# A change to a kernel

A Trainium2 kernel in raw Bass for eight cores. Each change is traced through the code before it is run; then its result is given, and at the end why.

## The inputs

From the reference program:

~~~python
D_MODEL = 1024
BATCH = 8
SEQ = 4096
DEPTH = 1
HEAD_DIM = 64
MIX_WIDTH = D_MODEL
ATTN_WIDTH = MIX_WIDTH // 2
SGU_WIDTH = MIX_WIDTH - ATTN_WIDTH
N_Q_HEADS = ATTN_WIDTH // HEAD_DIM
N_KV_HEADS = 2
Q_PER_KV = N_Q_HEADS // N_KV_HEADS
KV_WIDTH = N_KV_HEADS * HEAD_DIM
N_SGU_HEADS = 8
SGU_HEAD_DIM = SGU_WIDTH // N_SGU_HEADS
WINDOW = 128
BLOCK = 128
CHUNK = 128
NORM_EPS = 1e-5
NEG_INF = -1e30
SPLIT_SIZES = (ATTN_WIDTH, KV_WIDTH, KV_WIDTH, ATTN_WIDTH, SGU_WIDTH, SGU_WIDTH, SGU_WIDTH)
IN_WIDTH = sum(SPLIT_SIZES)
kernel_name = "hybrid_swa_sink_gmlp_parallel_heads"
def setup_inputs(seed: int = 0) -> dict:
    key = jax.random.key(seed)
    ks = jax.random.split(key, 12)
    f32 = jnp.float32
    x = jax.random.normal(ks[0], (BATCH, SEQ, D_MODEL), f32)
    norm_g = 1.0 + 0.02 * jax.random.normal(ks[1], (DEPTH, D_MODEL), f32)
    w_in = jax.random.normal(ks[2], (DEPTH, D_MODEL, IN_WIDTH), f32) * D_MODEL ** -0.5
    b_in = 0.02 * jax.random.normal(ks[3], (DEPTH, IN_WIDTH), f32)
    attn_sinks = 0.5 * jax.random.normal(ks[4], (DEPTH, N_Q_HEADS), f32)
    sgu_ln_g = 1.0 + 0.02 * jax.random.normal(ks[5], (DEPTH, SGU_WIDTH), f32)
    sgu_ln_b = 0.02 * jax.random.normal(ks[6], (DEPTH, SGU_WIDTH), f32)
    sgu_w = jax.random.normal(ks[7], (DEPTH, N_SGU_HEADS, CHUNK, CHUNK), f32) * CHUNK ** -0.5
    sgu_b = 1.0 + 0.02 * jax.random.normal(ks[8], (DEPTH, N_SGU_HEADS, CHUNK), f32)
    w_out = jax.random.normal(ks[9], (DEPTH, MIX_WIDTH, D_MODEL), f32) * MIX_WIDTH ** -0.5
    b_out = 0.02 * jax.random.normal(ks[10], (DEPTH, D_MODEL), f32)
    final_norm_g = 1.0 + 0.02 * jax.random.normal(ks[11], (D_MODEL,), f32)
    return {"x": x, "norm_g": norm_g, "w_in": w_in, "b_in": b_in,
            "attn_sinks": attn_sinks, "sgu_ln_g": sgu_ln_g, "sgu_ln_b": sgu_ln_b,
            "sgu_w": sgu_w, "sgu_b": sgu_b, "w_out": w_out, "b_out": b_out,
            "final_norm_g": final_norm_g}
~~~

## The kernel

This version passes the check below. Parts that the changes do not touch are left out, as marked.

~~~python
from contextlib import ExitStack
import numpy as np
import ml_dtypes
import concourse.bass as bass
import concourse.mybir as mybir
from concourse.bass_utils import run_bass_kernel_spmd
F32 = mybir.dt.float32
BF16 = mybir.dt.bfloat16
AF = mybir.ActivationFunctionType
ALU = mybir.AluOpType
D = 1024
T = 4096
NCORES = 8
NT = T // 128
NS = T // 512
INW = 2816
EPS = 1e-5
NCB = 22
CB_Q, CB_K, CB_V, CB_U, CB_VS, CB_ZS, CB_ZA = 0, 4, 5, 6, 10, 14, 18
FM = [0, 1, 2, 3, 4, 6, 7, 8, 9, 14, 15, 16, 17, 18, 19, 20, 21]
PA_G, PA_BIAS, PA_ID, PA_W = 0, 8, 25, 89
PB_SINK, PB_LNB, PB_LNG, PB_BV, PB_MZ, PB_MT, PB_MC, PB_W = 0, 4, 8, 12, 140, 204, 236, 300
PH_GELU, PH_SILU, PH_EXP = 0, 1, 2
PH_FUNC = (AF.Gelu, AF.Silu, AF.Exp)
LAT = 0.10
LAT_PE = 0.18
LAT_DMA = 1.6
DMA_US_PER_KB = 1.024 / 310.0
TABLE_US = 1.5
MODE_US = 0.10
ZERO = (12, 3, 3, 3)
TIE = 0.2
class Bank:
    def __init__(self, cls, size=1):
        self.cls, self.size = cls, size
        self.at = None
        self.users = []
        self.left = 0
class Op:
    __slots__ = ("alts", "deps", "alloc", "uses", "prio", "phase", "gate", "mode", "dsem", "kb", "n", "left", "outs",
                 "eng", "fn", "fin", "index", "dval", "nready", "final", "after", "port", "lat")
    def __init__(self):
        self.outs = []
        self.fin = None
        self.final = False
class Graph:
    def __init__(self):
        self.ops = []
        self.lw = {}
        self.rd = {}
    def op(self, eng, fn, reads=(), writes=(), cost=0.1, prio=0.0, alloc=(), uses=(), phase=None, gate=None, mode=None,
           dsem=None, kb=0, final=False, after=(), port=False, lat=LAT_DMA):
        o = Op()
        o.port, o.lat = port, lat
        o.alts = eng if isinstance(eng, dict) else {eng: (cost, fn)}
        deps = {}
        for k in reads:
            if k in self.lw:
                deps[id(self.lw[k])] = self.lw[k]
        for k in writes:
            if k in self.lw:
                deps[id(self.lw[k])] = self.lw[k]
            for r in self.rd.get(k, ()):
                deps[id(r)] = r
        for b in uses:
            w = b.users[0]
            deps[id(w)] = w
        o.deps = list(deps.values())
        o.after = tuple(after)
        o.alloc, o.uses = tuple(alloc), tuple(uses)
        for b in o.alloc:
            b.users.append(o)
        for b in o.uses:
            b.users.append(o)
        o.prio, o.phase, o.gate, o.mode, o.dsem, o.kb = prio, phase, gate, mode, dsem, kb
        o.n = len(self.ops)
        o.final = final
        for k in reads:
            self.rd.setdefault(k, []).append(o)
        for k in writes:
            self.lw[k] = o
            self.rd[k] = []
        self.ops.append(o)
        return o
class Scheduler:
    ENGS = ("pe", "act", "dve", "pool", "sp")
    CAPS = {"S": 4, "V": 2, "P": 4}
    PLACES = {"S": (0,), "V": (4, 6), "P": (6, 7, 5, 4)}
    def __init__(self, graph, warm, warmed):
        self.g, self.warm, self.warmed = graph, warm, warmed
    def run(self):
# ... lines 92 to 112 left out
        mode = [None]
        port = [0.0, None]
        def now_ready(o):
            t = 0.0
            for d in o.deps:
                e = d.eng
                lat = 0.0 if (e == "pe" and "pe" in o.alts) else LAT_PE if e == "pe" else LAT
                t = max(t, d.fin + lat)
            o.nready = t
            for e in o.alts:
                avail[e].append(o)
        def shares(o, e):
            return e == "pool" and o.dsem is None and o.alts[e][0] > 0.6 or e == "dve" and o.port
        def pick_banks(o):
            t, got, taken = 0.0, [], set()
# ... lines 128 to 149 left out
        while done < len(ops):
            best = None
            cp = phases[cur[0]] if cur[0] < len(phases) else 1 << 30
            for e in self.ENGS:
                eb = None
                for o in avail[e]:
# ... lines 156 to 168 left out
                    if shares(o, e):
                        est = max(est, port[0])
                    if len(o.alts) > 1:
                        mine = est + o.alts[e][0]
                        if any(max(free[x], o.nready, port[0] if shares(o, x) else 0.0) + c < mine - 1e-9 for x, (c, _) in o.alts.items() if x != e):
                            continue
                    key = (est, o.prio, o.n)
# ... lines 176 to 185 left out
            if e == "pe":
                if mode[0] != o.mode:
                    cost += MODE_US
                mode[0] = o.mode
            o.eng, o.fn = e, fn
            free[e] = est + cost
            if shares(o, e):
                if port[1] is not None and port[1].eng != e and port[1] not in o.deps:
                    o.deps.append(port[1])
                port[0], port[1] = est + cost, o
            if o.dsem is not None:
                start = max(dma_free[0], est + cost + 0.5)
                dma_free[0] = start + o.kb * DMA_US_PER_KB
                o.fin = dma_free[0] + o.lat
            else:
# ... lines 201 to 219 left out
            if o.phase is not None:
                phase_left[o.phase] -= 1
                while cur[0] < len(phases) and phase_left[phases[cur[0]]] == 0:
                    cur[0] += 1
                    if cur[0] < len(phases):
                        w = Op()
                        w.alts, w.deps, w.alloc, w.uses, w.dsem, w.phase = {}, [self.warmed], (), (), None, None
                        self.warmed = w
                        w.eng, w.fn = "act", self.warm(PH_FUNC[phases[cur[0]] % 3])
                        w.fin = free["act"] = free["act"] + TABLE_US
                        order["act"].append(w)
            done += 1
            for x in o.outs:
# ... lines 233 to 237 left out
def emit(nc, order, eng_sem):
    dcount = {}
    merged = {"pe": order["pe"], "act": order["act"], "dve": order["dve"], "pool": order["pool"], "sp": order["sp"]}
    for e, ops in merged.items():
        k = 0
        for o in ops:
            if o.dsem is not None:
                dcount[id(o.dsem)] = dcount.get(id(o.dsem), 0) + 16
                o.dval = dcount[id(o.dsem)]
            else:
                k += 1
                o.index = k
    def program(e):
        seen = {}
        items = []
        for o in merged[e]:
            need = {}
            for d in o.deps:
                if d.eng == "pe" and e == "pe":
                    continue
                sem, val = (d.dsem, d.dval) if d.dsem is not None else (eng_sem[d.eng], d.index)
                if seen.get(id(sem), 0) >= val:
                    continue
                if need.get(id(sem), (None, 0))[1] < val:
                    need[id(sem)] = (sem, val)
            for sem, val in need.values():
                seen[id(sem)] = val
            inc = (o.dsem, 16) if o.dsem is not None else (eng_sem[e], 1)
            items.append((o.fn, list(need.values()), inc))
        return items
    progs = {e: program(e) for e in merged}
    finals = {}
    for e in merged:
        for o in merged[e]:
            if o.final:
                finals[id(o.dsem)] = (o.dsem, max(o.dval, finals.get(id(o.dsem), (None, 0))[1]))
    def run(engine, items):
        for fn, waits, inc in items:
            for sem, val in waits:
                engine.wait_ge(sem, val)
            fn(engine).then_inc(inc[0], inc[1])
    def sync(e):
        run(e, progs["sp"])
        for sem, val in finals.values():
            e.wait_ge(sem, val)
    with nc.Block() as block:
        block.tensor(lambda e: run(e, progs["pe"]))
        block.scalar(lambda e: run(e, progs["act"]))
        block.vector(lambda e: run(e, progs["dve"]))
        block.gpsimd(lambda e: run(e, progs["pool"]))
        block.sync(sync)
def build_program():
    nc = bass.Bass("TRN2", target_bir_lowering=False)
    def din(name, shape, dt=F32):
        return nc.dram_tensor(name, list(shape), dt, kind="ExternalInput").ap()
# ... lines 293 to 302 left out
    out_d = nc.dram_tensor("out", [T, D], F32, kind="ExternalOutput").ap()
    with ExitStack() as es:
        def sb(name, shape, dt):
            return es.enter_context(nc.sbuf_tensor(name, list(shape), dt))
        def sem(name):
            return es.enter_context(nc.semaphore(name))
# ... lines 309 to 312 left out
        xa = sb("xa", [128, 4, D], F32)
        xe = sb("xe", [128, 4, D], F32)
        xn = sb("xn", [128, 4, D], BF16)
        xT = sb("xT", [128, 2, 8, 512], BF16)
        qT = sb("qT", [128, 2, 4, 512], BF16)
        kT = sb("kT", [128, 12, 128], BF16)
        v_r = sb("v_r", [128, 12, 128], BF16)
        zaT = sb("zaT", [128, 4, 512], BF16)
        uT = sb("uT", [128, 4, 512], BF16)
        zsT = sb("zsT", [128, 4, 512], BF16)
        vs_f = sb("vs_f", [128, 4, 512], F32)
        vln = sb("vln", [128, 4, 512], BF16)
        PT = sb("PT", [128, 2, 2, 768], BF16)
        msk = sb("msk", [128, 2, 768], BF16)
        LR = sb("LR", [128, 2, 512], F32)
        mixT = sb("mixT", [128, 2, 8, 512], BF16)
        sgt = sb("sgt", [128, 2, 512], F32)
        raw = xn[:].rearrange("p a b -> p (a b)").bitcast(F32).rearrange("p (c t) -> p c t", c=4)
        junk = sb("junk", [128, D], BF16)
        ones64 = sb("ones64", [128, 64], BF16)
        esink = sb("esink", [128, 4], F32)
        bvs = sb("bvs_sb", [128, 512], F32)
        WT = sb("WT_bf", [128, 8, 128], BF16)
        Cmat = sb("Cmat", [128, 4, 128], F32)
        pa = sb("pack_a_sb", [128, PA_W], F32)
        pb = sb("pack_b_sb", [128, PB_W], F32)
        gcol, bias_fm = pa[:, PA_G:PA_G + 8], pa[:, PA_BIAS:PA_BIAS + 17]
        ident = pa[:, PA_ID:PA_W].bitcast(BF16)
        lnb, lng = pb[:, PB_LNB:PB_LNB + 4], pb[:, PB_LNG:PB_LNG + 4]
        bv_bc = pb[:, PB_BV:PB_BV + 128]
        mz, mt, mc = (pb[:, a:b].bitcast(BF16) for a, b in ((PB_MZ, PB_MT), (PB_MT, PB_MC), (PB_MC, PB_W)))
        bout = sb("bout_sb", [128, D], F32)
        gf = sb("gf_sb", [128, D], F32)
        nh = sb("neghalf", [128, 4], F32)
        dmy = sb("dmy", [128, 2], F32)
        st_ss = sb("st_ss", [128, 2, 4], F32)
        st_ms = sb("st_ms", [128, 2, 4], F32)
        st_rs = sb("st_rs", [128, 2, 4], F32)
        st_bn = sb("st_bn", [128, 4, 6], F32)
        st_mv = sb("st_mv", [128, 4, 2], F32)
        st_ve = sb("st_ve", [128, 4], F32)
        st_lr = sb("st_lr", [128, 4], F32)
        st_fs = sb("st_fs", [128, 4], F32)
        st_fm = sb("st_fm", [128, 4], F32)
        st_fr = sb("st_fr", [128, 4], F32)
        pp = es.enter_context(nc.psum_tensor("pp", [128, 8, 512], F32))
        def bank(h):
            return pp[:, h.at, :]
        def banks(h):
            return pp[:, h.at:h.at + h.size, :]
        eng_sem = {e: sem("s_" + e) for e in ("pe", "act", "dve", "pool")}
        d_xa = [sem(f"d_xa{i}") for i in range(4)]
        d_xe = [sem(f"d_xe{i}") for i in range(4)]
        d_st = [sem(f"d_st{i}") for i in range(4)]
        d_wo = [sem(f"d_wo{i}") for i in range(8)]
        d_tr = [sem(f"d_tr{i}") for i in range(4)]
        G = Graph()
        d_once = []
        def load_const(key, dst, src, eng="act", kb=64, prio=0.0, after=()):
            s = sem(f"d_c{len(d_once)}")
            d_once.append(s)
            G.op(eng, lambda e: e.dma_start(out=dst, in_=src), writes=[key] if isinstance(key, str) else key, cost=0.5,
                 dsem=s, kb=kb, prio=prio, after=after)
        def warm(func):
            return lambda e: e.activation(out=dmy[:, 1:2], in_=dmy[:, 0:1], func=func)
        def load_xa(st, tt):
            after = [w_op[13 + 2 * tt]] if st == 1 else ()
            G.op("act" if st == 0 and tt % 2 else "sp", lambda e: e.dma_start(out=xa[:, tt, :], in_=x_d[(4 * st + tt) * 128:(4 * st + tt + 1) * 128, :]),
                 writes=[("xa", tt)], cost=0.5, dsem=d_xa[tt], kb=512, prio=st - 1.5 + 0.01 * tt if st else -9.5, after=after)
        for tt in range(4):
            load_xa(0, tt)
        load_const(["c_gcol", "c_ident", "c_biasfm"], pa[:], pa_d, eng="act", kb=48, prio=-9.6)
        G.op("dve", lambda e: e.memset(vln[:, 0, :], 0.0), writes=["warm0"], cost=0.2, prio=-9)
        G.op("pool", lambda e: e.memset(nh[:], -0.5), writes=["nh"], prio=-9)
        G.op("pool", lambda e: e.memset(dmy[:], 1.0), writes=["dmy"], prio=-9)
        G.op("pool", lambda e: e.memset(ones64[:], 1.0), writes=["ones64"], prio=-9)
        warmed = G.op("act", warm(AF.Gelu), reads=["dmy"], writes=["dmy1"], cost=1.5, prio=-9)
        mix32 = mixT[:].bitcast(F32).rearrange("p a b c -> p (a b c)")
        w_op = {}
        def load_w(cb):
            i = cb % 8
            if i < 4:
                stage, key, s = xe[:, i, :], [("xe", i, 0), ("xe", i, 1)], d_xe[i]
            else:
                stage, key, s = mix32[:, (i - 4) * D:(i - 3) * D], [("mst", i - 4)], d_st[i - 4]
            o = G.op("sp", lambda e: e.dma_start(out=stage, in_=win_d[cb]), reads=[] if cb else [("xa", 1)], writes=key, cost=0.5, dsem=s, kb=512,
                     prio=-1.4 + 0.01 * cb, after=[w_op[cb - 1]] if cb else ())
            w_op[cb] = o
            if cb in FM:
                dst = w_fm[:, FM.index(cb), :, :]
            elif cb == CB_V:
                dst = w_v[:]
            else:
                dst = w_vs[:, :, (cb - CB_VS) * 128:(cb - CB_VS + 1) * 128]
            src = stage.rearrange("p (k c) -> p k c", k=8)
            gb = gcol.unsqueeze(2).to_broadcast([128, 8, 128])
            fn = lambda e: e.tensor_tensor(out=dst, in0=src, in1=gb, op=ALU.mult)
            G.op({"dve": (1.22, fn), "pool": (2.6, fn)}, None, reads=key + ["c_gcol"], writes=[("w", cb)], prio=-1.0 + 0.01 * cb, port=True)
        def square_x(st, tt):
            par = st % 2
            G.op("act", lambda e: e.activation(out=junk[:], in_=xa[:, tt, :], func=AF.Square, accum_out=st_ss[:, par, tt:tt + 1]),
                 reads=[("xa", tt)], writes=["junk", ("ss", par, tt)], cost=1.25, prio=(st - 1.0 if st > 1 else -2.0) + 0.01 * tt + 0.05)
        def rstd_x(st, tts):
            par = st % 2
            a, b = tts[0], tts[-1] + 1
            G.op("pool", lambda e: e.tensor_scalar(out=st_ms[:, par, a:b], in0=st_ss[:, par, a:b], scalar1=1.0 / D, scalar2=EPS,
                                                   op0=ALU.mult, op1=ALU.add),
                 reads=[("ss", par, t) for t in tts], writes=[("ms", par, t) for t in tts], cost=0.19, prio=st - 1.0 if st > 1 else -2.0)
            G.op("pool", lambda e: e.tensor_tensor(out=st_rs[:, par, a:b], in0=st_ms[:, par, a:b], in1=nh[:, 0:b - a], op=ALU.pow),
                 reads=[("ms", par, t) for t in tts] + ["nh"], writes=[("rs", par, t) for t in tts], cost=0.57, prio=st - 1.0 if st > 1 else -2.0)
        def scale_x(st, tt):
            par = st % 2
            fa = lambda e: e.activation(out=xn[:, tt % 4, :], in_=xa[:, tt, :], func=AF.Copy, scale=st_rs[:, par, tt:tt + 1])
            fd = lambda e: e.tensor_scalar(out=xn[:, tt % 4, :], in0=xa[:, tt, :], scalar1=st_rs[:, par, tt:tt + 1], scalar2=None,
                                           op0=ALU.mult)
            G.op({"act": (1.16, fa), "dve": (0.75, fd)}, None, reads=[("xa", tt), ("rs", par, tt)], writes=[("xn", tt % 4)],
                 prio=(st - 0.9 if st > 1 else -2.0) + 0.01 * tt, port=True)
            if st + 1 < NS:
                load_xa(st + 1, tt)
        def xkeys(st, ts):
            return [("xT", st % 2, t) for t in ts]
        def transpose_x(st, tt):
            xb = st % 2
            if st > 1:
                G.op("sp", lambda e: e.dma_start_transpose(out=xT[:, xb, :, tt * 128:(tt + 1) * 128], in_=xn[:, tt % 4, :]),
                     reads=[("xn", tt % 4)], writes=[("xT", xb, tt)], cost=0.5, dsem=d_tr[tt], kb=400, lat=4.0, prio=st - 0.8 + 0.04 * tt)
                return
            h = Bank("P")
            hd = []
            if st == 0:
                hd = [Bank("P")]
                def zero(e):
                    for i in range(ZERO[tt]):
                        ins = e.matmul(bank(hd[0]), lhsT=vln[:, 0, 0:128], rhs=vln[:, 0, :], start=True, stop=True)
                    return ins
                G.op("pe", zero, reads=["warm0"] + ([("tr", tt - 1)] if tt else []), cost=0.43 * ZERO[tt] if tt == 0 else 0.22 * ZERO[tt],
                     alloc=hd, prio=-5, mode="full")
            def tr(e):
                pt = bank(h).bitcast(BF16).rearrange("p (c t) -> p c t", c=8)
                for c in range(8):
                    ins = e.transpose(pt[:, c, :], xn[:, tt % 4, c * 128:(c + 1) * 128], ident)
                return ins
# ... lines 455 to 457 left out
            def ps(h=h):
                return bank(h).bitcast(BF16).rearrange("p (c t) -> p c t", c=8)
            G.op({"dve": (0.68, lambda e: e.tensor_copy(out=out, in_=ps())), "act": (1.06, lambda e: e.activation(out=out, in_=ps(), func=AF.Copy))},
                 None, uses=[h], writes=[("xT", xb, tt)], prio=st - 0.79 + 0.04 * tt if st else -3)
        def fm_group(st, cb, dst, key, func, prio):
            h = Bank("P")
            xb = st % 2
            def mm(e):
                for k in range(8):
                    ins = e.matmul(bank(h), lhsT=w_fm[:, FM.index(cb), k, :], rhs=xT[:, xb, k, :], start=(k == 0), stop=(k == 7))
                return ins
            ph = None if func is None else 3 * st + (PH_GELU if func == AF.Gelu else PH_SILU)
            G.op("pe", mm, reads=xkeys(st, range(4)) + [("w", cb)], cost=1.73, alloc=[h], prio=prio, mode="full", gate=ph)
            bias = bias_fm[:, FM.index(cb):FM.index(cb) + 1]
            if func is None:
                G.op({"dve": (0.745, lambda e: e.tensor_scalar(out=dst, in0=bank(h), scalar1=bias, scalar2=None, op0=ALU.add)),
                      "act": (0.69, lambda e: e.activation(out=dst, in_=bank(h), func=AF.Identity, bias=bias))},
                     None, uses=[h], reads=["c_biasfm"], writes=[key], prio=prio)
            else:
                G.op("act", lambda e: e.activation(out=dst, in_=bank(h), func=func, bias=bias), uses=[h], reads=["c_biasfm"],
                     writes=[key], cost=0.69, prio=prio - 0.3, phase=ph)
        def qkv(st):
# ... lines 480 to 486 left out
            def mmv(e):
                for tt in range(4):
                    for k in range(8):
                        ins = e.matmul(bank(h)[:, tt * 128:(tt + 1) * 128], lhsT=xT[:, xb, k, tt * 128:(tt + 1) * 128],
                                       rhs=w_v[:, k, :], start=(k == 0), stop=(k == 7))
                return ins
            G.op("pe", mmv, reads=xkeys(st, range(4)) + [("w", CB_V)], cost=1.79, alloc=[h], prio=v0 + 0.3, mode="full")
            def vsrc(lo, a, b):
                return bank(h).rearrange("p (a c) -> p a c", a=4)[lo:lo + 64, a:b, :]
            def vop(lo, a, b, slot):
                G.op("dve", lambda e: e.tensor_tensor(out=v_r[lo:lo + 64, slot:slot + b - a, :], in0=vsrc(lo, a, b),
                                                      in1=bv_bc[lo:lo + 64].unsqueeze(1).to_broadcast([64, b - a, 128]), op=ALU.add),
                     uses=[h], reads=["c_bv"], writes=[("v", lo, slot + i) for i in range(b - a)], cost=0.15 + 0.134 * (b - a), prio=v0 + 0.3)
            vop(0, 0, 4, ks)
# ... lines 501 to 505 left out
        def vs_first(hs):
            for c in range(4):
                def mmvs(e, c=c):
                    for tt in range(4):
                        for k in range(8):
                            ins = e.matmul(bank(hs[tt])[:, c * 128:(c + 1) * 128], lhsT=xT[:, 0, k, tt * 128:(tt + 1) * 128],
                                           rhs=w_vs[:, k, c * 128:(c + 1) * 128], start=(k == 0), stop=(k == 7))
                    return ins
                G.op("pe", mmvs, reads=xkeys(0, range(4)) + [("w", CB_VS + c)],
                     writes=[("vs0", t) for t in range(4)], cost=1.8, alloc=hs if c == 0 else (),
                     uses=() if c == 0 else hs, prio=-0.38 + 0.02 * c, mode="full")
        def vs_tile(st, tt, h=None):
            xb, vb = st % 2, (4 * st + tt) % 4
            v0 = st - 0.38 + 0.02 * tt
            if h is None:
                h = Bank("P")
                def mmvs(e):
                    for k in range(8):
                        ins = e.matmul(bank(h), lhsT=xT[:, xb, k, tt * 128:(tt + 1) * 128], rhs=w_vs[:, k, :], start=(k == 0),
                                       stop=(k == 7))
                    return ins
                G.op("pe", mmvs, reads=[("xT", xb, tt)] + [("w", CB_VS + c) for c in range(4)], cost=1.73,
                     alloc=[h], prio=v0, mode="full", gate=3 * st - 1)
            G.op("dve", lambda e: e.tensor_tensor(out=vs_f[:, vb, :], in0=bank(h), in1=bvs[:], op=ALU.add), uses=[h],
                 reads=([("vs0", tt)] if st == 0 else []) + ["c_bvs"], writes=[("vs_f", vb)], cost=0.68, prio=v0 - 0.3)
            G.op("act", lambda e: e.activation(out=vs_f[:, vb, :], in_=vs_f[:, vb, :], func=AF.Gelu), writes=[("vs_f", vb)],
                 cost=0.6, prio=v0 - 0.3, phase=3 * st + PH_GELU)
            G.op("dve", lambda e: e.bn_stats(out=st_bn[:, vb, :], in_=vs_f[:, vb, :]), reads=[("vs_f", vb)], writes=[("bn", vb)],
                 cost=0.69, prio=v0)
            G.op("dve", lambda e: e.bn_aggr(out=st_mv[:, vb, :], in_=st_bn[:, vb, :]), reads=[("bn", vb)], writes=[("mv", vb)],
                 cost=0.18, prio=v0)
            G.op("pool", lambda e: e.tensor_scalar(out=st_ve[:, vb:vb + 1], in0=st_mv[:, vb, 1:2], scalar1=1.0, scalar2=EPS,
                                                   op0=ALU.mult, op1=ALU.add),
                 reads=[("mv", vb)], writes=[("ve", vb)], cost=0.19, prio=v0)
            G.op("pool", lambda e: e.tensor_tensor(out=st_lr[:, vb:vb + 1], in0=st_ve[:, vb:vb + 1], in1=nh[:, 0:1], op=ALU.pow),
                 reads=[("ve", vb), "nh"], writes=[("lr", vb)], cost=0.57, prio=v0)
            G.op("dve", lambda e: e.tensor_scalar(out=vln[:, tt, :], in0=vs_f[:, vb, :], scalar1=st_mv[:, vb, 0:1],
                                                  scalar2=st_lr[:, vb:vb + 1], op0=ALU.subtract, op1=ALU.mult),
                 reads=[("vs_f", vb), ("mv", vb), ("lr", vb)], writes=[("vln", tt)], cost=0.55, prio=v0 + 0.1, port=True)
        def gelu_part(st):
            for c in range(4):
                fm_group(st, CB_U + c, uT[:, c, :], ("uT", c), AF.Gelu, st - 0.46 + 0.02 * c)
            hs = [Bank("P") if st == 0 else None for _ in range(4)]
            if st == 0:
                vs_first(hs)
            for tt in range(4):
                vs_tile(st, tt, hs[tt])
        def silu_part(st):
            for c in range(4):
                fm_group(st, CB_ZS + c, zsT[:, c, :], ("zsT", c), AF.Silu, st - 0.22 + 0.02 * c)
            for c in range(4):
                fm_group(st, CB_ZA + c, zaT[:, c, :], ("zaT", c), AF.Silu, st - 0.14 + 0.02 * c)
        def mix_part(st):
            mb = st % 2
            for jj in range(4):
                h = Bank("P")
                def mmg(e, jj=jj, h=h):
                    for pc in range(4):
                        for hh in range(2):
                            hd = 2 * jj + hh
                            ins = e.matmul(bank(h)[hh * 64:(hh + 1) * 64, pc * 128:(pc + 1) * 128],
                                           lhsT=vln[:, pc, hd * 64:(hd + 1) * 64], rhs=WT[:, hd, :], start=True, stop=True)
                    return ins
                v0 = st - 0.12 + 0.01 * jj
                G.op("pe", mmg, reads=[("vln", pc) for pc in range(4)] + ["WT", ("Cmat", jj)], cost=0.45, alloc=[h], prio=v0 - 5, mode="col")
                sb_ = jj % 2
                G.op("pool", lambda e, jj=jj: e.tensor_tensor(out=uT[:, jj, :], in0=uT[:, jj, :], in1=zsT[:, jj, :], op=ALU.mult),
                     reads=[("uT", jj), ("zsT", jj)], writes=[("uT", jj)], cost=1.27, prio=v0)
                G.op("dve", lambda e, jj=jj, h=h, sb_=sb_: e.scalar_tensor_tensor(
                    out=sgt[:, sb_, :].rearrange("p (c t) -> p c t", c=4), in0=bank(h).rearrange("p (c t) -> p c t", c=4),
                    scalar=lng[:, jj:jj + 1], in1=Cmat[:, jj, :].unsqueeze(1).to_broadcast([128, 4, 128]), op0=ALU.mult, op1=ALU.add),
                    uses=[h], reads=["c_lng", ("Cmat", jj)], writes=[("sgt", sb_)], cost=0.745, prio=v0 - 0.5)
                fn = lambda e, jj=jj, sb_=sb_: e.tensor_tensor(out=mixT[:, mb, 4 + jj, :], in0=sgt[:, sb_, :], in1=uT[:, jj, :], op=ALU.mult)
                G.op({"dve": (0.70, fn), "pool": (1.16, fn)}, None, reads=[("sgt", sb_), ("uT", jj)],
                     writes=[("mixS", mb, jj), ("mst", 2 * mb), ("mst", 2 * mb + 1)], prio=v0, port=True)
        def attention(st, j):
            n = 4 * st + j
# ... lines 583 to 589 left out
            S = Bank("S", 4)
            def mms(e):
                sv = banks(S)
                for q0, cs in ((0, (0, 3)), (1, (3, 4))):
                    for g in range(2):
                        gs = slice(g * 64, (g + 1) * 64)
                        for r, slot in ((0, s1), (1, s0)):
                            if first and r == 1:
                                continue
                            ins = e.matmul(sv[r * 64:(r + 1) * 64, 2 * g + q0, 0:128 * (cs[1] - cs[0])], lhsT=kT[gs, slot, r * 64:(r + 1) * 64],
                                           rhs=qT[gs, qb, cs[0]:cs[1], j * 128:(j + 1) * 128], start=True, stop=True)
                for g in range(2):
                    gs = slice(g * 64, (g + 1) * 64)
                    for r, slot in ((0, s0), (1, s1)):
                        if first and r == 0:
                            continue
                        ins = e.matmul(sv[r * 64:(r + 1) * 64, 2 * g + 1, 128:384], lhsT=kT[gs, slot, r * 64:(r + 1) * 64],
                                       rhs=qT[gs, qb, :, j * 128 + r * 64:j * 128 + r * 64 + 64], start=True, stop=True)
                return ins
            G.op("pe", mms, reads=[("qT", qb, c) for c in range(4)] + [("kT", (n - 1) // 4 % 3), ("kT", n // 4 % 3)], cost=0.45, alloc=[S],
                 prio=v0 - 10, mode="quad", gate=ph)
            if first:
                G.op("dve", lambda e: e.memset(v_r[64:128, s1, :], 0.0), writes=[("v", 64, s1)], prio=-8, cost=0.2)
                G.op("dve", lambda e: e.memset(PT[64:128, p2, :, 0:512], 0.0), writes=[("PT", p2)], prio=-8, cost=0.9)
                def ex(e):
                    e.activation(out=PT[0:64, p2, :, 0:384], in_=banks(S)[0:64, 0::2, 0:384], func=AF.Exp, scale=0.125)
                    e.activation(out=PT[0:64, p2, :, 384:512], in_=banks(S)[0:64, 1::2, 0:128], func=AF.Exp, scale=0.125)
                    return e.activation(out=PT[64:128, p2, :, 512:768], in_=banks(S)[64:128, 1::2, 128:384], func=AF.Exp, scale=0.125)
                def mk(e):
                    e.tensor_tensor(out=PT[0:64, p2, :, 0:512], in0=PT[0:64, p2, :, 0:512], in1=msk[0:64, :, 0:512], op=ALU.mult)
                    return e.tensor_tensor(out=PT[64:128, p2, :, 512:768], in0=PT[64:128, p2, :, 512:768], in1=msk[64:128, :, 512:768], op=ALU.mult)
            else:
                def ex(e):
                    return e.activation(out=PT[:, p2, :, :].rearrange("p g (b c) -> p (g b) c", b=2), in_=banks(S)[:, :, 0:384], func=AF.Exp, scale=0.125)
                def mk(e):
                    return e.tensor_tensor(out=PT[:, p2, :, :], in0=PT[:, p2, :, :], in1=msk[:], op=ALU.mult)
            G.op("act", ex, uses=[S], writes=[("PT", p2)], cost=2.0 if first else 1.47, prio=v0 - 0.5, phase=ph)
            G.op("dve", mk, reads=["msk"], writes=[("PT", p2)], cost=0.96, prio=v0 - 0.5, port=True)
            V = Bank("V", 2)
            def mmpv(e):
                vb = banks(V)
                for half in range(2):
                    hs_ = slice(half * 64, half * 64 + 64)
                    for lhs, c0, st_ in ((v_r, 0, True), (None, 256, False)):
                        for g in range(2):
                            rhs = PT[:, p2, g, 0:512].rearrange("p (c q) -> p c q", c=4)[:, :, hs_]
                            lhsT = ones64[:, :] if lhs is None else v_r[:, s1, g * 64:(g + 1) * 64]
                            ins = e.matmul(vb[g * 64:(g + 1) * 64, half, c0:c0 + 256], lhsT=lhsT, rhs=rhs, start=st_,
                                           stop=first and half == 0, skip_group_check=True)
                for lhs, c0 in ((v_r, 0), (None, 256)):
                    for half, slot in ((0, s0), (1, s2)):
# ... lines 641 to 643 left out
                        for g in range(2):
                            lhsT = ones64[hr, :] if lhs is None else v_r[hr, slot, g * 64:(g + 1) * 64]
                            ins = e.matmul(vb[g * 64:(g + 1) * 64, half, c0:c0 + 256], lhsT=lhsT,
                                           rhs=PT[hr, p2, g, 512:768], start=False, stop=True, skip_group_check=True)
                return ins
            vkeys = [("v", 0, s1), ("v", 64, s2), ("v", 64, s1)] + ([] if first else [("v", 0, s0)])
# ... lines 650 to 652 left out
            def lnop(e):
                for c in range(4):
                    ins = e.activation(out=LR[:, lb, c * 128:(c + 1) * 128].rearrange("p (h q) -> p h q", h=2),
                                       in_=banks(V)[:, :, 256 + c * 64:320 + c * 64], func=AF.Ln, bias=esink[:, c:c + 1])
                return ins
            G.op("act", lnop, uses=[V], reads=["esink"], writes=[("LR", lb)], cost=1.25, prio=v0 - 0.6, phase=ph)
            G.op("act", lambda e: e.activation(out=LR[:, lb, :], in_=LR[:, lb, :], func=AF.Exp, scale=-1.0), reads=[("LR", lb)],
                 writes=[("LR", lb)], cost=0.63, prio=v0 - 0.6, phase=ph)
            if last:
                G.op("dve", lambda e: e.tensor_tensor(out=raw[:, :, j * 128:(j + 1) * 128].rearrange("p c (h q) -> p c h q", h=2),
                                                      in0=banks(V)[:, :, 0:256].rearrange("p h (c q) -> p c h q", c=4),
                                                      in1=LR[:, lb, :].rearrange("p (c h q) -> p c h q", c=4, h=2), op=ALU.mult),
                     uses=[V], reads=[("LR", lb)], writes=[("raw", j)] + [("xn", i) for i in range(4)], cost=0.69, prio=v0 - 0.6)
                return
            G.op("dve", lambda e: e.tensor_tensor(out=LR[:, lb, :].rearrange("p (c h q) -> p c h q", c=4, h=2),
                                                  in0=banks(V)[:, :, 0:256].rearrange("p h (c q) -> p c h q", c=4),
                                                  in1=LR[:, lb, :].rearrange("p (c h q) -> p c h q", c=4, h=2), op=ALU.mult),
                 uses=[V], writes=[("LR", lb)], cost=0.69, prio=v0 - 0.6)
            G.op("pool", lambda e: e.tensor_tensor(out=mixT[:, mb, 0:4, j * 128:(j + 1) * 128],
                                                   in0=LR[:, lb, :].rearrange("p (c q) -> p c q", c=4),
                                                   in1=zaT[:, :, j * 128:(j + 1) * 128], op=ALU.mult),
                 reads=[("LR", lb)] + [("zaT", c) for c in range(4)],
                 writes=[("mixA", mb, j), ("mst", 2 * mb), ("mst", 2 * mb + 1)], cost=1.15, prio=v0 - 0.5)
        def gate_last():
            mb = (NS - 1) % 2
            for c in range(4):
                fn = lambda e, c=c: e.tensor_tensor(out=mixT[:, mb, c, :], in0=raw[:, c, :], in1=zaT[:, c, :], op=ALU.mult)
                G.op({"dve": (0.70, fn), "pool": (1.16, fn)}, None, reads=[("raw", j) for j in range(4)] + [("zaT", c)],
                     writes=[("mixA", mb, j) for j in range(4)] if c == 0 else [("mixC", c)], prio=NS - 1.6 + 0.01 * c, port=True)
        def load_xe(n):
            s = n % 4
            st = n // 4
            if st == NS - 1:
                r, keys = xa, [("xa", s)]
            else:
                r, keys = xe, [("xe", s, 0), ("xe", s, 1)]
                G.op("sp", lambda e: e.dma_start(out=xe[:, s, :], in_=x_d[n * 128:(n + 1) * 128, :]), writes=keys,
                     cost=0.5, dsem=d_xe[s], kb=512, prio=st + 0.2 + 0.1 * s)
            fn = lambda e: e.tensor_tensor(out=r[:, s, :], in0=r[:, s, :], in1=bout[:], op=ALU.add)
            G.op({"pool": (2.35, fn)}, None, reads=["c_bout"], writes=keys, prio=st + 0.4 + 0.1 * s, port=True)
        def out_tile(n):
            st, tt, s = n // 4, n % 4, n % 4
            mb = st % 2
            r, rk, dst_ = (xa, "xh", d_st) if st == NS - 1 else (xe, "xe", d_xe)
            rin = [("xa", s)] if st == NS - 1 else []
            v0 = st + 1.0 + 0.12 * tt
            if st == NS - 1:
                v0 = st + 0.3 + 0.1 * tt
            for hf in range(2):
                h = Bank("P")
                def mmo(e, hf=hf, h=h):
                    for ec in range(8):
                        ins = e.matmul(bank(h), lhsT=mixT[:, mb, ec, tt * 128:(tt + 1) * 128], rhs=w_out[:, ec, hf * 512:(hf + 1) * 512],
                                       start=(ec == 0), stop=(ec == 7))
                    return ins
                G.op("pe", mmo, reads=[("mixA", mb, tt)] + ([("mixC", c) for c in (1, 2, 3)] if st == NS - 1 else []) + [("mixS", mb, jj) for jj in range(4)] + [("w_out", k) for k in range(8)],
                     cost=1.73, alloc=[h], prio=v0 + 0.05 * hf, mode="full")
                G.op("dve", lambda e, hf=hf, h=h: e.tensor_tensor(out=r[:, s, hf * 512:(hf + 1) * 512], in0=bank(h),
                                                                  in1=r[:, s, hf * 512:(hf + 1) * 512], op=ALU.add),
                     uses=[h], reads=rin, writes=[(rk, s, hf)], cost=0.68, prio=v0 - 0.5)
            G.op("act", lambda e: e.activation(out=junk[:], in_=r[:, s, :], func=AF.Square, accum_out=st_fs[:, s:s + 1]),
                 reads=[(rk, s, 0), (rk, s, 1)], writes=["junk", ("fs", s)], cost=1.25, prio=v0)
            G.op("pool", lambda e: e.tensor_scalar(out=st_fm[:, s:s + 1], in0=st_fs[:, s:s + 1], scalar1=1.0 / D, scalar2=EPS,
                                                   op0=ALU.mult, op1=ALU.add), reads=[("fs", s)], writes=[("fm", s)], cost=0.19, prio=v0)
            G.op("pool", lambda e: e.tensor_tensor(out=st_fr[:, s:s + 1], in0=st_fm[:, s:s + 1], in1=nh[:, 0:1], op=ALU.pow),
                 reads=[("fm", s), "nh"], writes=[("fr", s)], cost=0.57, prio=v0)
            G.op("dve", lambda e: e.scalar_tensor_tensor(out=r[:, s, :], in0=r[:, s, :], scalar=st_fr[:, s:s + 1], in1=gf[:],
                                                         op0=ALU.mult, op1=ALU.mult),
                 reads=[("fr", s), "c_gf"], writes=[(rk, s, 0), (rk, s, 1)], cost=1.29, prio=v0, port=True)
            G.op("sp", lambda e: e.dma_start(out=out_d[n * 128:(n + 1) * 128, :], in_=r[:, s, :]),
                 reads=[(rk, s, 0), (rk, s, 1)], cost=0.5, dsem=dst_[s], kb=512, prio=v0, final=True)
        def setup_late():
            stage_w = LR[:].rearrange("p a (h t) -> p (a h) t", t=128)
            load_const([("LR", 0), ("LR", 1)], stage_w, wT_d, eng="sp", kb=512, prio=-0.95, after=[w_op[21]])
            load_const(["c_sink", "c_lnb", "c_lng", "c_bv", "c_mask"], pb[:], pb_d, eng="pool", kb=134, prio=-8.9)
            load_const("c_bvs", bvs[:], bvs_d, eng="sp", kb=256, prio=-1.4 + 0.125)
            load_const("c_bsB", Cmat[:], bsB_d, eng="sp", kb=256, prio=-0.94, after=[w_op[21]])
            G.op("dve", lambda e: e.tensor_tensor(out=WT[:], in0=stage_w, in1=mc.unsqueeze(1).to_broadcast([128, 8, 128]), op=ALU.mult),
                 reads=[("LR", 0), ("LR", 1), "c_mask"], writes=["WT"], cost=1.2, prio=-0.3)
            G.op("act", lambda e: e.activation(out=esink[:], in_=pb[:, PB_SINK:PB_SINK + 4], func=AF.Exp), reads=["c_sink"], writes=["esink"], cost=0.25,
                 prio=0, phase=PH_EXP)
            for g in range(2):
                G.op("dve", lambda e, g=g: e.tensor_copy(out=msk[:, g, 0:512].rearrange("p (c q) -> p c q", c=4),
                                                         in_=mz.unsqueeze(1).to_broadcast([128, 4, 128])),
                     reads=["c_mask", ("w", 3)], writes=["msk"], cost=0.4, prio=-0.3, port=True)
                G.op("dve", lambda e, g=g: e.tensor_copy(out=msk[:, g, 512:768].rearrange("p (c q) -> p c q", c=4),
                                                         in_=mt.unsqueeze(1).to_broadcast([128, 4, 64])),
                     reads=["c_mask", ("w", 3)], writes=["msk"], cost=0.3, prio=-0.3, port=True)
            h = Bank("P")
            def cmat_mm(e):
                for jj in range(4):
                    for hh in range(2):
                        ins = e.matmul(bank(h)[hh * 64:(hh + 1) * 64, jj * 128:(jj + 1) * 128], lhsT=ones64[:, :], rhs=WT[:, 2 * jj + hh, :],
                                       start=True, stop=True)
                return ins
            G.op("pe", cmat_mm, reads=["ones64", "WT"], alloc=[h], cost=0.6, prio=-9, mode="col")
            def cm(e):
                for jj in range(4):
                    ins = e.scalar_tensor_tensor(out=Cmat[:, jj, :], in0=bank(h)[:, jj * 128:(jj + 1) * 128], scalar=lnb[:, jj:jj + 1],
                                                 in1=Cmat[:, jj, :], op0=ALU.mult, op1=ALU.add)
                return ins
            G.op("dve", cm, uses=[h], reads=["c_lnb"], writes=["c_bsB"] + [("Cmat", jj) for jj in range(4)], cost=1.3, prio=-0.3)
            load_const("c_bout", bout[:], bout_d, eng="sp", kb=512, prio=-0.3, after=[w_op[21]])
            load_const("c_gf", gf[:], gf_d, eng="sp", kb=512, prio=-0.3, after=[w_op[21]])
        def load_w_out():
            wout_v = wout_d.rearrange("(k p) c -> k p c", p=128)
            for k in range(8):
                G.op("pool", lambda e, k=k: e.dma_start(out=w_out[:, k, :], in_=wout_v[k]), reads=[("w", 21)], writes=[("w_out", k)],
                     dsem=d_wo[k], kb=512, cost=0.6, prio=-0.1)
        for cb in range(NCB):
            load_w(cb)
        for tt in range(4):
            square_x(0, tt)
            rstd_x(0, [tt])
# ... lines 767 to 804 left out
        _MAKESPAN, _ORDER = sched.makespan, order
# ... lines 806 to 826 left out
    def words(m):
        return np.ascontiguousarray(m.astype(ml_dtypes.bfloat16)).view(f32)
# ... lines 829 to 838 left out
_NC_CACHE = {}
# ... lines 840 to 854 left out
~~~

## The check

Each version is built for the chip and then run in the instruction-level simulator with its race detector on. The run must end, and the outputs must be finite and agree with the reference within bounds. A version can fail by a data race, a semaphore race, a deadlock, NaN or inf, wrong values, a read of memory that it has not written, or a refusal by the build. The simulator fills memory that was never written with NaN and refuses most reads of bytes that still belong to an earlier tile. The race detector takes semaphore waits and drains, with what follows from them, as order. Queue order serves between TensorE's matmuls and transposes, except in the row-tile case below; on another engine it does not order a compute instruction's write after an earlier compute instruction's read, whatever the distance. It also counts as data races, when nothing orders them, two engines on one PSUM bank and 32-partition quadrant, reads included; two matmuls from different row tiles of one tiling mode into one bank and quadrant; and two Pool instructions in which different Q7 cores both read or both write the same 16 partitions, the cores being counted from each operand's start partition. A wait on an engine's compute instruction covers its earlier compute instructions. Most reads of SBUF or PSUM bytes last written under another tensor's name are refused, padding included.

## Change 1, to the kernel above

~~~diff
--- before.py
+++ after.py
@@ -355,6 +355,7 @@
         st_fs = sb("st_fs", [128, 4], F32)
         st_fm = sb("st_fm", [128, 4], F32)
         st_fr = sb("st_fr", [128, 4], F32)
+        st_fe = sb("st_fe", [128, 4], F32)
         pp = es.enter_context(nc.psum_tensor("pp", [128, 8, 512], F32))
         def bank(h):
             return pp[:, h.at, :]
@@ -710,15 +711,44 @@
                 G.op("dve", lambda e, hf=hf, h=h: e.tensor_tensor(out=r[:, s, hf * 512:(hf + 1) * 512], in0=bank(h),
                                                                   in1=r[:, s, hf * 512:(hf + 1) * 512], op=ALU.add),
                      uses=[h], reads=rin, writes=[(rk, s, hf)], cost=0.68, prio=v0 - 0.5)
+                if n == NT - 1:
+                    G.op("act", lambda e, hf=hf: e.activation(out=junk[:, hf * 512:(hf + 1) * 512], in_=r[:, s, hf * 512:(hf + 1) * 512], func=AF.Square,
+                                                              accum_out=st_fe[:, hf:hf + 1]),
+                         reads=[(rk, s, hf)], writes=["junk" if hf == 0 else "junk1", ("fe", hf)], cost=0.8, prio=v0 - 0.7)
+                    G.op("dve", lambda e, hf=hf: e.tensor_tensor(out=xe[:, 0, hf * 512:(hf + 1) * 512], in0=r[:, s, hf * 512:(hf + 1) * 512],
+                                                                 in1=gf[:, hf * 512:(hf + 1) * 512], op=ALU.mult),
+                         reads=[(rk, s, hf), "c_gf"], writes=[("xe", 0, hf)], cost=0.66, prio=v0 - 0.2, port=True)
+            if n == NT - 1:
+                G.op("pool", lambda e: e.tensor_scalar(out=st_fe[:, 2:3], in0=st_fe[:, 0:1], scalar1=1.0 / D, scalar2=EPS,
+                                                       op0=ALU.mult, op1=ALU.add), reads=[("fe", 0)], writes=[("fe", 2)], cost=0.19, prio=v0)
+                G.op("dve", lambda e: e.scalar_tensor_tensor(out=st_fm[:, s:s + 1], in0=st_fe[:, 1:2], scalar=1.0 / D, in1=st_fe[:, 2:3],
+                                                             op0=ALU.mult, op1=ALU.add),
+                     reads=[("fe", 1), ("fe", 2)], writes=[("fm", s)], cost=0.1, prio=v0 - 0.8)
+                G.op("pool", lambda e: e.tensor_tensor(out=st_fr[:, s:s + 1], in0=st_fm[:, s:s + 1], in1=nh[:, 0:1], op=ALU.pow),
+                     reads=[("fm", s), "nh"], writes=[("fr", s)], cost=0.57, prio=v0)
+                G.op("act", lambda e: e.activation(out=r[:, s, 0:512], in_=xe[:, 0, 0:512], func=AF.Copy, scale=st_fr[:, s:s + 1]),
+                     reads=[("fr", s), ("xe", 0, 0)], writes=[(rk, s, 0)], cost=0.6, prio=v0)
+                G.op("dve", lambda e: e.tensor_scalar(out=r[:, s, 512:1024], in0=xe[:, 0, 512:1024], scalar1=st_fr[:, s:s + 1], scalar2=None,
+                                                      op0=ALU.mult), reads=[("fr", s), ("xe", 0, 1)], writes=[(rk, s, 1)], cost=0.4, prio=v0, port=True)
+                for hf, eng, ds in ((0, "act", d_st[s]), (1, "sp", d_xe[s])):
+                    G.op(eng, lambda e, hf=hf: e.dma_start(out=out_d[n * 128:(n + 1) * 128, hf * 512:(hf + 1) * 512], in_=r[:, s, hf * 512:(hf + 1) * 512]),
+                         reads=[(rk, s, hf)], cost=0.5, dsem=ds, kb=256, prio=v0, final=True)
+                return
             G.op("act", lambda e: e.activation(out=junk[:], in_=r[:, s, :], func=AF.Square, accum_out=st_fs[:, s:s + 1]),
                  reads=[(rk, s, 0), (rk, s, 1)], writes=["junk", ("fs", s)], cost=1.25, prio=v0)
             G.op("pool", lambda e: e.tensor_scalar(out=st_fm[:, s:s + 1], in0=st_fs[:, s:s + 1], scalar1=1.0 / D, scalar2=EPS,
                                                    op0=ALU.mult, op1=ALU.add), reads=[("fs", s)], writes=[("fm", s)], cost=0.19, prio=v0)
             G.op("pool", lambda e: e.tensor_tensor(out=st_fr[:, s:s + 1], in0=st_fm[:, s:s + 1], in1=nh[:, 0:1], op=ALU.pow),
                  reads=[("fm", s), "nh"], writes=[("fr", s)], cost=0.57, prio=v0)
-            G.op("dve", lambda e: e.scalar_tensor_tensor(out=r[:, s, :], in0=r[:, s, :], scalar=st_fr[:, s:s + 1], in1=gf[:],
-                                                         op0=ALU.mult, op1=ALU.mult),
-                 reads=[("fr", s), "c_gf"], writes=[(rk, s, 0), (rk, s, 1)], cost=1.29, prio=v0, port=True)
+            if n == NT - 2:
+                G.op("act", lambda e: e.activation(out=r[:, s, :], in_=r[:, s, :], func=AF.Copy, scale=st_fr[:, s:s + 1]),
+                     reads=[("fr", s)], writes=[(rk, s, 0), (rk, s, 1)], cost=1.16, prio=v0)
+                G.op("pool", lambda e: e.tensor_tensor(out=r[:, s, :], in0=r[:, s, :], in1=gf[:], op=ALU.mult),
+                     reads=["c_gf"], writes=[(rk, s, 0), (rk, s, 1)], cost=2.35, prio=v0)
+            else:
+                G.op("dve", lambda e: e.scalar_tensor_tensor(out=r[:, s, :], in0=r[:, s, :], scalar=st_fr[:, s:s + 1], in1=gf[:],
+                                                             op0=ALU.mult, op1=ALU.mult),
+                     reads=[("fr", s), "c_gf"], writes=[(rk, s, 0), (rk, s, 1)], cost=1.29, prio=v0, port=True)
             G.op("sp", lambda e: e.dma_start(out=out_d[n * 128:(n + 1) * 128, :], in_=r[:, s, :]),
                  reads=[(rk, s, 0), (rk, s, 1)], cost=0.5, dsem=dst_[s], kb=512, prio=v0, final=True)
         def setup_late():
~~~

### Trace

**Step 1: the hunks.**
- Hunk 1 adds `st_fe`, `[128, 4]` F32, 16 bytes per partition.
- Hunk 2a, for n = 31 (s = 3): each half gets an ACT Square into half of `junk` with a sum in `st_fe[:, hf]`, and a DVE product with `gf` into `xe[:, 0, half]`.
- Hunk 2b: Pool writes `st_fe[:, 2:3]`, DVE writes `st_fm[:, 3:4]`, Pool writes `st_fr[:, 3:4]`.
- Hunk 2c: ACT and DVE write the scaled halves back to `r[:, 3, :]`.
- Hunk 2d: two half stores, `(0, "act", d_st[s])` and `(1, "sp", d_xe[s])`, then `return`.
- Hunk 2e, for n = 30: the DVE scale is split into an ACT scale and a Pool multiply by `gf`.

**Step 2: space.** In bytes per partition, `xa` through `xT` take 57344. `qT`, `kT` and `v_r` bring 71680; `zaT`, `uT` and `zsT` 83968; `vs_f` and `vln` 96256; `PT`, `msk` and `LR` 109568; `mixT` and `sgt` 130048. `junk`, `ones64`, `esink`, `bvs`, `WT` and `Cmat` bring 138384; the packs 139940; `bout` and `gf` 148132; the small tiles 148460. The weight declarations are left out; by their indexing they hold 34816 + 2048 + 8192 + 16384 = 61440, giving 209900. The Trainium skill's SBUF page gives about 208 KiB usable, 212992. On that sum, 16 more bytes fit.

**Step 3: the statistics chain.** Is `st_fe` written before it is read? Column 0 is written under `("fe", 0)` and read by Pool under that key. Column 2 is written under `("fe", 2)` and column 1 under `("fe", 1)`; the DVE op reads both. The arithmetic is (s0/D + EPS) + s1/D, which equals the mean square plus EPS. `st_fr` waits on `("fm", s)`. All operands are in SBUF, so the Pool operands avoid PSUM. This chain is sound.

**Step 4: the borrowed `xe` slot 0.** Its last earlier use is tile n = 28's predecessor in slot 0 outside the last supertile, n = 24, because `st == NS - 1` uses `xa`. That store reads `("xe", 0, 0)` and `("xe", 0, 1)`. The new DVE writes carry the same keys, so they depend on the store through `self.rd`, and its completion wait comes with that.

**Step 5: `junk1`.** The half-1 Square writes `junk[:, 512:1024]` under `"junk1"`, while tile 30's Square wrote all of `junk` under `"junk"`. The half-0 Square waits for tile 30's, and the half-1 Square has no dependency of its own on either; it is covered against tile 30's through its place behind a wait that ACT has already passed, such as the half-0 Square's. `junk` has no reader in the printed lines. This name is a weak spot, but it concerns the end of the run.

**Step 6: tile 30.** ACT rewrites both `(rk, s, hf)` keys after reading `("fr", s)`. Pool lists both as writes, so it waits for ACT, and the store reads both. The product is x · rstd · gf, as before.

**Step 7: the store on ACT.** Who else increments `d_st[3]`? `load_w` does: `stage, key, s = mix32[...], [("mst", i - 4)], d_st[i - 4]` with `i = cb % 8`. For index 3, i = 7, so cb = 7 and cb = 15 (23 is past `NCB` = 22). Both are `G.op("sp", ...)`. Before the change, the n = 31 store was also on `sp`, after them, with values 16, 32, 48 in queue order.

**Step 8: how `emit` numbers them.** `merged` is built in the order pe, act, dve, pool, sp, and the first loop does `dcount[id(o.dsem)] = dcount.get(id(o.dsem), 0) + 16; o.dval = dcount[id(o.dsem)]` as it walks each engine's whole list. The count follows the engine lists and ignores time. With the new op on ACT:
- act: half-0 store of n = 31, `dval` = 16
- sp: load cb 7, `dval` = 32
- sp: load cb 15, `dval` = 48

Does the passing code already share a semaphore between ACT and SP? It does in `load_xa`: `d_xa[1]` and `d_xa[3]` are first used on ACT for st = 0 and on SP afterwards. There the ACT transfer is also the earliest, so counting ACT first gives the true values. In the new case the ACT transfer is the latest.

**Step 9: the run by hand.** `d_st[3]` starts at 0. Load cb 7 completes and brings it to 16. The weight multiply for cb 7 reads `("mst", 3)`, whose `lw` is load cb 7, so `program` yields the wait `(d_st[3], 32)`. It blocks at 16.

Can load cb 15 supply the other 16? It writes `("mst", 3)`, so its deps hold load cb 7 through `self.lw` and the cb 7 multiply through `self.rd`. Its wait on the load is itself `d_st[3] >= 32`. `seen` is filled only from waits, and no earlier SP op has a reason for this one to be met. SP therefore stops before issuing cb 15. The remaining source is the n = 31 store on ACT, which needs output tile 31, hence `("w", cb)` for all blocks. The cycle closes with the value fixed at 16.

**Step 10: can scheduling avoid it?** The `Scheduler` uses `deps` and simulated `fin` times and never `dval`, so it builds an order without noticing. The numbering depends only on the store being on ACT and the two loads on SP, both fixed engines. Left-out parts of `run` affect order within lists; the printed `emit` does the numbering in full.

**Step 11: the other store.** The half-1 store uses `d_xe[3]` on SP, where all `d_xe[3]` transfers live, and it comes last. Its value is consistent. For `d_st[3]`, `finals` would wait only for 16, which would not cover the last store, but that line is never reached.

**Step 12: weighing.** The `d_st[3]` misnumbering is certain on every schedule and bites in weight loading, long before the `junk1` and final-wait weaknesses could matter. The forecast is a deadlock: the cb 7 consumer and the SP queue wait for `d_st[3]` to reach 32 while it stands at 16.

Verdict before the run: it deadlocks (chance of passing: 3 in 100).

### Result

The version deadlocked.

~~~text
DeadlockException: Deadlock detected!
simulate(): machine quiescent with 5 timeline(s) still parked — deadlock:
  Core 0: ACT waits for PE, PE waits for DVE, DVE waits for ACT.
  Core 0: ACT is stuck at I-3952 (EventSemaphore, just before kernel.py:478): s_pe (Sem100) is 15 and must be >= 16. PE I-205 (Matmult, kernel.py:468) would add 1, but comes 8 instructions after I-197, where PE is stuck; 333 more instructions would add to it.
  Core 0: PE is stuck at I-197 (EventSemaphore, just before kernel.py:468): s_dve (Sem102) is 20 and must be >= 21. DVE I-4878 (TensorTensor, kernel.py:410) would add 1, but comes 1 instruction after I-4877, where DVE is stuck; 405 more instructions would add to it.
  Core 0: DVE is stuck at I-4877 (EventSemaphore, just before kernel.py:410): d_st3 (Sem115) is 16 and must be >= 32. ACT I-4831 (DMACopy, kernel.py:734) would add 16, but comes 879 instructions after I-3952, where ACT is stuck; 1 more instruction would add to it.
  Core 0: SP is stuck at I-6451 (EventSemaphore, just before kernel.py:399): d_st3 (Sem115) is 16 and must be >= 32. ACT I-4831 (DMACopy, kernel.py:734) would add 16, but comes 879 instructions after I-3952, where ACT is stuck; 1 more instruction would add to it.
  Core 0: PL is stuck at I-5843 (EventSemaphore, just before kernel.py:419): s_act (Sem101) is 13 and must be >= 17. ACT I-3953 (Activation, kernel.py:478) would add 1, but comes 1 instruction after I-3952, where ACT is stuck; 356 more instructions would add to it.
~~~

## Trying a fix

Steps 7 to 9 found it. d_st3 (Sem115) is 16 from load cb 7, while DVE I-4877 and SP I-6451 need 32, because ACT I-4831, the last tile's half-0 store, took value 16. That store needs a semaphore of its own; it can then stay on ACT.

~~~diff
--- before.py
+++ after.py
@@ -368,4 +368,5 @@
         d_wo = [sem(f"d_wo{i}") for i in range(8)]
         d_tr = [sem(f"d_tr{i}") for i in range(4)]
+        d_fin = sem("d_fin")
         G = Graph()
         d_once = []
@@ -731,5 +732,5 @@
                 G.op("dve", lambda e: e.tensor_scalar(out=r[:, s, 512:1024], in0=xe[:, 0, 512:1024], scalar1=st_fr[:, s:s + 1], scalar2=None,
                                                       op0=ALU.mult), reads=[("fr", s), ("xe", 0, 1)], writes=[(rk, s, 1)], cost=0.4, prio=v0, port=True)
-                for hf, eng, ds in ((0, "act", d_st[s]), (1, "sp", d_xe[s])):
+                for hf, eng, ds in ((0, "act", d_fin), (1, "sp", d_xe[s])):
                     G.op(eng, lambda e, hf=hf: e.dma_start(out=out_d[n * 128:(n + 1) * 128, hf * 512:(hf + 1) * 512], in_=r[:, s, hf * 512:(hf + 1) * 512]),
                          reads=[(rk, s, hf)], cost=0.5, dsem=ds, kb=256, prio=v0, final=True)
~~~

With d_fin only on ACT, loads cb 7 and cb 15 get 16 and 32 on d_st[3], their true order, and finals waits for d_fin at 16. One more semaphore stays under the 256 on the core, of which some are reserved. The remaining risk is the junk1 name, whose half-1 Square is ordered against tile 30's only through its place behind a wait that ACT has already passed, such as the half-0 Square's, and the d_xe[3] reuse, where the final wait counts every transfer. Both look sound on the expected order. Chance of passing: 88 in 100.

The patched version passed the check.

The run confirms that separate numbering removes the deadlock, and that `junk1` and the reused `d_xe[3]` draw no report in this schedule; the patched version was not run on a chip. The patch cures the fault and gives up no overlap or part of the change, at the price of one more semaphore. The numbering rule in `emit` stays as it was. It could be mended there too, by counting each semaphore's transfers in an order that their dependencies enforce; the scheduler's estimated times alone would not guarantee that order.

## Why change 1 failed

The rule comes from `emit`: it counts a shared semaphore by engine list, in the order of `merged`, whatever the time order. Numbers and completions agree when the engine walked first also completes its transfers first, and each engine's own transfers complete in list order, as their dependencies enforce here. In the passing kernel all three transfers on `d_st[3]` sat on SP in time order, which protected these lines.

A chip would hang too, since the emitted waits cannot be met; the Trainium skill's page on debugging hangs lists unsatisfiable semaphore waits as a cause.

The trace in hindsight. Steps 8 and 9 decided it, and they hold. The sums in step 2 recount to 148460 and 209900, but its weight sizes rest on left-out declarations. Step 8's comparison with `d_xa[1]` and `d_xa[3]` holds: their ACT transfers are the earliest. The `junk1` doubt of step 5 did not show: the patched version keeps that name and passes, though the half-1 Square still has no dependency of its own on tile 30's and is covered through its place behind a wait that ACT has already passed, such as the half-0 Square's, so another schedule could differ. The final wait of 16 in step 11 was not reached in the failing run; in the patched version `finals` waits for 16 on `d_fin`, which has one transfer.

To carry over. When a DMA that shares a semaphore moves to another issuing engine, recompute the wait values as the emitter numbers them and compare them with the order in which the transfers complete. For a wait on less than the semaphore's full total, numbering by engine list is right only if the first-listed engine's transfers are also sure to complete first.
